# A change to a kernel

A Trainium2 kernel in Tile. Each change is traced through the code before it is run; then its result is given, and at the end why.

## The inputs

From the reference program:

~~~python
D_MODEL = 1024
BATCH = 1
SEQ = 1024
DEPTH = 2
HEAD_DIM = 64
N_HEADS = D_MODEL // HEAD_DIM
D_FF = 4 * D_MODEL
DECAY_LORA = 64
AAA_LORA = 64
GATE_LORA = 160
N_SHIFT_MIX = 6
BLOCK_Q = 128
N_A_LAYERS = DEPTH // 2
N_B_LAYERS = DEPTH - N_A_LAYERS
NORM_EPS = 1e-6
GN_EPS = 64e-5
kernel_name = "rwkv7_fox_yoco_hybrid"
_drawn_inputs = setup_inputs
def setup_inputs(seed: int = 0) -> dict:
    key = jax.random.key(seed)
    ks = iter(jax.random.split(key, 40))
    D, H, N, F = D_MODEL, N_HEADS, HEAD_DIM, D_FF
    nA, nB = N_A_LAYERS, N_B_LAYERS
    nrm = lambda shape, s: s * jax.random.normal(next(ks), shape, jnp.float32)
    gain = lambda shape: 1.0 + nrm(shape, 0.05)
    decay_base = jnp.linspace(-6.5, -1.5, D, dtype=jnp.float32)
    inp = {}
    inp["x"] = jax.random.normal(next(ks), (BATCH, SEQ, D), jnp.float32)
    inp["rwkv_norm_g"] = gain((nA, D))
    inp["rwkv_mu"] = jax.random.uniform(next(ks), (nA, N_SHIFT_MIX, D), jnp.float32)
    inp["rwkv_w_rkv"] = nrm((nA, 3, D, D), D ** -0.5)
    inp["rwkv_w0"] = decay_base[None] + nrm((nA, D), 0.1)
    inp["rwkv_w1"] = nrm((nA, D, DECAY_LORA), D ** -0.5)
    inp["rwkv_w2"] = nrm((nA, DECAY_LORA, D), 0.1 * DECAY_LORA ** -0.5)
    inp["rwkv_a0"] = nrm((nA, D), 0.1)
    inp["rwkv_a1"] = nrm((nA, D, AAA_LORA), D ** -0.5)
    inp["rwkv_a2"] = nrm((nA, AAA_LORA, D), 0.1 * AAA_LORA ** -0.5)
    inp["rwkv_g1"] = nrm((nA, D, GATE_LORA), D ** -0.5)
    inp["rwkv_g2"] = nrm((nA, GATE_LORA, D), GATE_LORA ** -0.5)
    inp["rwkv_k_k"] = 0.85 + nrm((nA, D), 0.05)
    inp["rwkv_k_a"] = 1.0 + nrm((nA, D), 0.05)
    inp["rwkv_r_k"] = nrm((nA, H, N), 0.1)
    inp["rwkv_lnx_w"] = gain((nA, D))
    inp["rwkv_lnx_b"] = nrm((nA, D), 0.02)
    inp["rwkv_w_o"] = nrm((nA, D, D), 0.5 * D ** -0.5)
    inp["kv_norm_g"] = gain((D,))
    inp["kv_w"] = nrm((D, 2 * D + H), D ** -0.5)
    inp["kv_f_bias"] = jax.random.uniform(next(ks), (H,), jnp.float32, 0.5, 3.0)
    inp["k_norm_g"] = gain((H, N))
    inp["attn_norm_g"] = gain((nB, D))
    inp["attn_w_q"] = nrm((nB, D, D), D ** -0.5)
    inp["q_norm_g"] = gain((nB, H, N))
    inp["attn_w_o"] = nrm((nB, D, D), 0.5 * D ** -0.5)
    inp["mlp_norm_g"] = gain((DEPTH, D))
    inp["mlp_w_in"] = nrm((DEPTH, D, F), D ** -0.5)
    inp["mlp_w_out"] = nrm((DEPTH, F, D), 0.5 * F ** -0.5)
    return inp
def setup_inputs(seed=0):
    import zlib
    import numpy as np
    out = dict(_drawn_inputs(seed))
    spreads = {}
    factors = {'rwkv_w1': 8.0,
     'rwkv_w2': 8.0,
     'rwkv_a0': 4.564,
     'rwkv_a1': 4.69,
     'rwkv_a2': 4.699,
     'rwkv_k_k': 4.335,
     'rwkv_k_a': 3.537,
     'rwkv_lnx_w': 4.108,
     'rwkv_lnx_b': 8.0,
     'kv_norm_g': 4.897,
     'k_norm_g': 8.0,
     'attn_norm_g': 8.0,
     'q_norm_g': 8.0}
    for name, (base, spread) in spreads.items():
        noise = np.random.default_rng([zlib.crc32(name.encode()), seed]).standard_normal(out[name].shape)
        drawn = base * np.exp(spread * noise) if base else spread * noise
        out[name] = __import__('jax').numpy.asarray(drawn.astype(out[name].dtype))
    for name, factor in factors.items():
        out[name] = (out[name] * factor).astype(out[name].dtype)
    return out
~~~

## The kernel

This version passes the check below. Parts that the changes do not touch are left out, as marked.

~~~python
import math
from contextlib import ExitStack, contextmanager, nullcontext
import concourse.bass as bass
import concourse.tile as tile
from concourse import mybir
from concourse.masks import make_identity
F32 = mybir.dt.float32
F32R = mybir.dt.float32r
AF = mybir.ActivationFunctionType
ALU = mybir.AluOpType
AX = mybir.AxisListType
PSUM = bass.MemoryType.PSUM
DRAM = bass.MemoryType.DRAM
P = 128
T = 1024
D = 1024
H = 16
N = 64
NK = D // P
C = 64
NCH = T // C
HC = NCH // 2
F = 4096
EXPH = math.exp(-0.5)
# ... lines 25 to 32 stand in the diff
TCKW = dict(schedule_with_timeline_sim=True)
HALF = [slice(0, 64), slice(64, 128)]
ENG = {
    "m0": {"n0": "spss", "n1": "vvvvvvvv", "r": "vsvssvssssssssss", "Bh": "ssssssss", "Bl": "ppppvpvv", "t1":
# ... lines 37 to 48 left out
class K:
    pass
def engine(k, e):
    return {"v": k.nc.vector, "s": k.nc.scalar, "p": k.nc.gpsimd}[e]
def copy_on(k, e, out, x):
    (k.nc.scalar.copy if e == "s" else engine(k, e).tensor_copy)(out, x)
def scale_on(k, e, out, x, col):
    if e == "s":
# ... lines 57 to 74 stand in the diff
    k.ident = cp.tile([P, P], F32, name="ident")
    make_identity(nc, k.ident)
    k.eps = {e: cp.tile([P, 1], F32, name=f"eps{i}") for i, e in enumerate((1e-6, 64e-5))}
    for e, t in k.eps.items():
        nc.vector.memset(t, e)
def load_cols(k, a, pool, which):
# ... lines 81 to 92 left out
    for g, group in list(enumerate(groups))[which:which + 1]:
# ... lines 94 to 100 left out
        tp = k.psB.tile([P, P], F32, tag="psB", name="pc_ps")
# ... lines 102 to 127 left out
def rwkv_keep(k):
    cp, dr = k.const, k.dram
    k.sc = cp.tile([P, NK, NCH], F32, name="sc")
    k.ns2 = cp.tile([P, NK, NCH], F32, name="ns2")
    k.bon = cp.tile([P, NK, H], F32, name="bon")
    k.d_vb = dr.tile([2, T, NK, N], F32, name="d_vb")
    k.d_vh = dr.tile([2, T, NK, N], F32, name="d_vh")
    k.d_KR = dr.tile([NCH, P, NK, 2, C], F32, name="d_KR")
    k.d_BK = dr.tile([NCH, P, NK, 2, C], F32, name="d_BK")
    k.d_N = [dr.tile([2, P, 32, 32], F32, name=f"d_N{i}") for i in range(2)]
    k.d_E = [dr.tile([P, HC, C + 1], F32, name=f"d_E{i}") for i in range(2 * NK)]
    k.d_T = dr.tile([NK * 64, 32, 32], F32, name="d_T")
    k.d_B = dr.tile([NK * 64, 32, 32], F32, name="d_B")
def prep_pools(k, prep, a, lp):
# ... lines 142 to 147 left out
    k.E = [w.tile([P, HC, C + 1], F32, name=f"E{i}") for i in range(2)]
    for E in k.E:
# ... lines 150 to 152 left out
def head_mask(k, pool):
    k.heads = pool.tile([P, 32], F32, name="heads")
    k.nc.gpsimd.memset(k.heads, 0.0)
    for h, hs in enumerate(HALF):
        k.nc.gpsimd.memset(k.heads[hs, h:h + 1], 1.0)
# ... lines 158 to 169 left out
    for h, hs in enumerate(HALF):
        for c in range(2):
            copy(dst[hs, c::2], sums[HALF[c], :, h])
def prep_decay(k, p, hf, lora):
# ... lines 174 to 176 left out
    E = k.E[hf]
    nc.scalar.activation(E[:, :, 1:C + 1], Em, AF.Exp, scale=-0.5 * EXPH)
    nc.scalar.activation(Em, Em, AF.Exp, scale=0.5 * EXPH)
# ... lines 180 to 182 left out
def prep_unit(k, p, hf, pool, kt, decay):
    nc, w = k.nc, k.pw
    cc = slice(HC * hf, HC * hf + HC)
    col = {n: a[:, p:p + 1] for n, a in k.col.items()}
    H3 = [P, HC, C]
    a, E, Em = decay
    kt = kt[:, 512 * hf:512 * hf + 512].rearrange("p (c t) -> p c t", t=C)
    if (2 * p + hf) % 4 < 3:
        KK = pool.tile(H3, F32, tag="v", name="KK", bufs=3)
    else:
        KK = w.tile(H3, F32, tag="KK", name="KK")
    BK = w.tile([P, HC, 2, C], F32, tag="BK", name="BK", bufs=3)
    sq = w.tile(H3, F32, tag="sq", name="sq", bufs=2)
    nc.scalar.activation(sq, kt, AF.Square, scale=col["k_k"])
    nc.vector.scalar_tensor_tensor(KK, kt, col["k_k"], E[:, :, 0:C], op0=ALU.mult, op1=ALU.mult)
    nc.sync.dma_start(k.d_KR[cc, :, p, 0].rearrange("c q t -> q c t"), KK)
    nc.vector.tensor_tensor(Em, kt, Em, op=ALU.mult)
    nc.gpsimd.tensor_scalar(BK[:, :, 0, :], a, 1.0, col["k_kh"], op0=ALU.add, op1=ALU.mult)
    nc.vector.tensor_tensor(BK[:, :, 0, :], Em, BK[:, :, 0, :], op=ALU.mult)
    nc.scalar.activation(a, a, AF.Identity, scale=col["k_ah"], bias=col["k_a1"])
# ... lines 203 to 207 left out
def prep_pair(k, p, units):
# ... lines 209 to 214 left out
    for c in range(NCH):
        for h, hs in enumerate(HALF):
            _, KK, BK = units[c // HC]
            nc.tensor.matmul(np_[h][HALF[c % 2], c // 2], BK[hs, c % HC, 0], KK[hs, c % HC], start=True, stop=True)
    for h in range(2):
        N_ = units[h][1]
        nc.vector.tensor_tensor(N_, np_[h], nt[:, :, h:h + 1].broadcast_to([P, HC, C]), op=ALU.mult)
        u = 2 * (p % 4) + h
        for c in range(2):
            for d in range(2):
                s0 = u % 4 * 32 + (c * 2 + d) * HC
                q = 64 * c + 32 * d
# ... lines 227 to 239 stand in the diff
    cc = slice(HC * hf, HC * hf + HC)
    r = o.rearrange("p (c t) -> p c t", t=C)
    E = E[:, :, 1:C + 1]
    nc.vector.tensor_tensor(E, r, E, op=ALU.mult)
    nc.vector.scalar_tensor_tensor(kt, E, k.col["r_k"][:, p:p + 1], kt, op0=ALU.mult, op1=ALU.mult)
    nc.sync.dma_start(k.d_KR[cc, :, p, 1].rearrange("c q t -> q c t"), E)
    return kt
def prep_inverse(k, b, pool):
# ... lines 248 to 261 left out
    for g in range(2):
        r0 = (2 * b + g) * P
# ... lines 264 to 266 left out
def rec_pools(k, ctx, a):
    nc, tc = k.nc, k.tc
    k.rc = ctx.enter_context(tc.tile_pool(name="rc", bufs=1, reuse_waits="tile"))
    k.rw = ctx.enter_context(tc.tile_pool(name="rw", bufs=2, reuse_waits="tile"))
    k.rw1 = ctx.enter_context(tc.tile_pool(name="rw1", bufs=1, reuse_waits="tile"))
    k.rzz = ctx.enter_context(tc.tile_pool(name="rzz", bufs=2, reuse_waits="tile"))
# ... lines 273 to 276 left out
    k.KRB, k.TT = [], []
    for i in range(2):
        with tc.issue_after(k.gate_end.ins) if i else nullcontext():
            kr = k.rz.tile([P, 2, T], F32, tag=f"KRz{i}", name=f"KRz{i}")
# ... lines 281 to 284 left out
    with tc.issue_after(k.gate_end.ins):
        k.PR = k.rc.tile([P, NK, 2, C], F32, name="PR")
# ... lines 287 to 290 left out
        for kr in range(2):
# ... lines 292 to 294 left out
    k.lnw = k.rc.tile([P, NK, C], F32, name="lnw")
# ... lines 296 to 299 left out
FIRST = 3
def pinned(k, c):
    return k.tc.keep_in_program_order if c < FIRST else lambda x: x
class Pinned:
    def __init__(self, tc):
        self.tc = tc
    def matmul(self, *args, **kw):
        return self.tc.keep_in_program_order(self.tc.nc.tensor.matmul(*args, **kw))
    def transpose(self, *args):
        return self.tc.keep_in_program_order(self.tc.nc.tensor.transpose(*args))
QUART = [slice(0, 32), slice(64, 96)]
LANES = [(slice(0, 32), slice(32, 64)), (slice(64, 96), slice(96, 128))]
def rec_values(k, c):
# ... lines 313 to 326 stand in the diff
    B11 = k.rc.tile([P, NK, 32], F32, tag="B11", name="B11")
    BT2 = k.rc.tile([P, NK // 2, 32], F32, tag="BT2", name="BT2")
    AE = w.tile([P, NK, 2, 2, C], F32, tag="AE", name="AE")
    BKt = w.tile([P, NK, P], F32, tag="BKt", name="BKt")
    return dict(c=c, KR=KR, TT=TT, BK=BK, B11=B11, BT2=BT2, AE=AE, BKt=BKt)
def rec_load_blocks(k, s):
    nc, c, TT, B11, BT2 = k.nc, *(s[n] for n in ("c", "TT", "B11", "BT2"))
# ... lines 334 to 350 stand in the diff
        for ap, hs in zip(aps, HALF):
            k.pe.matmul(ap[:, j], s["BK"][hs, 4 * p4 + j], s["KR"][hs, 4 * p4 + j], start=True, stop=True)
    for h, ap in enumerate(aps):
        pinned(k, s["c"] - 1)(
            k.nc.vector.tensor_tensor(s["AE"][:, 4 * p4:4 * p4 + 4, h], ap, k.mask, op=ALU.mult))
def rec_turn(k, s, p4):
# ... lines 357 to 363 stand in the diff
    O1 = s["O1"] = k.rw1.tile([P, NK // 2, 32], F32, tag="O1", name="O1")
    op = k.psA.tile([P, NK // 2, 32], F32, tag="psA", name="op")
# ... lines 366 to 372 stand in the diff
            pin(nc.vector.tensor_tensor(AE[hs, :, h, 0], KR[hs, :, 0], decays(k, c, h), op=ALU.mult))
    if c > FIRST:
        rec_scale_r(k, s)
def decays(k, c, h):
# ... lines 377 to 383 stand in the diff
        for lanes in LANES:
            q = lanes[p % 2]
# ... lines 386 to 392 stand in the diff
    for p in range(NK):
        for h, hs in enumerate(HALF):
# ... lines 395 to 401 stand in the diff
    if c:
        for p in range(NK):
            for h, hs in enumerate(HALF):
                k.pe.matmul(yp[hs, p], k.PR[:, p, h], Z[:, h, p], start=p == 0, stop=False)
    yield
    sa = k.psC.tile([P, NK, C], F32, tag="psC", name="sa")
    for p in range(NK):
        for h, hs in enumerate(HALF):
            k.pe.matmul(sa[hs, p], s["TT"][:, p, h, :], Ps[:, p], start=True, stop=True)
    for h, hs in enumerate(HALF):
        pinned(k, c)(nc.vector.tensor_tensor(Z[hs, h], sa[hs], k.ns2[hs, :, c:c + 1].broadcast_to([64, NK, C]),
                                             op=ALU.mult))
def rec_state(k, s, Z, Zn, St):
    nc, c = k.nc, s["c"]
    u = k.psC.tile([P, NK, C], F32, tag="psC", name="u")
    for p in range(NK):
        for h, hs in enumerate(HALF):
            k.pe.matmul(u[hs, p], s["BKt"][:, p, hs], Z[:, h, p], start=True, stop=True)
    for h, hs in enumerate(HALF):
        if St is None:
            pinned(k, c)(nc.vector.tensor_copy(Zn[hs, h], u[hs]))
        else:
            pinned(k, c)(nc.vector.tensor_tensor(Zn[hs, h], u[hs], St[hs], op=ALU.add))
    if c == NCH - 2:
# ... lines 426 to 432 stand in the diff
    for p in range(NK):
        for h, hs in enumerate(HALF):
            k.pe.matmul(s["yp"][hs, p], s["AE"][:, p, h, 1, :], Z[:, h, p], start=c == 0 and p == 0,
                        stop=p == NK - 1)
def rec_norm(k, s):
    nc, w, w1, c = k.nc, k.rw, k.rw1, s["c"]
    S3 = [P, NK, C]
# ... lines 440 to 446 stand in the diff
    pin = pinned(k, c)
# ... lines 448 to 454 stand in the diff
def rec_norm2(k, s):
    nc, w, c = k.nc, k.rw, s["c"]
# ... lines 457 to 471 stand in the diff
    pin = pinned(k, s["c"] + 1)
    zp = k.psA.tile([P, NK, C], F32, tag="psA", name="zp")
    for j in range(NK // 2):
        k.pe.transpose(flat(zp[:, 2 * j:2 * j + 2]), flat(s["Y"][:, 2 * j:2 * j + 2]), k.ident)
    z = s["Y"]
# ... lines 477 to 483 stand in the diff
    with ExitStack() as ctx:
        rec_pools(k, ctx, a)
        wop = k.wop = ctx.enter_context(tc.tile_pool(name="r_wo", bufs=1, reuse_waits="tile"))
        wo = {}
        with tc.issue_after(k.gate_end.ins):
            rec_fetch(k, 0)
            cur = rec_load(k, 0)
            Z = rec_values(k, 0)
        def load_wo(i):
            early = i in EARLY
            hi, lo = ((k.woe if early else wop).tile([P, D], F32R, tag=f"wo{2 * ((i + 4) % NK) + j}", name=f"wo{'hl'[j]}{i}")
                      for j in range(2))
            wo[i] = (hi, lo)
            for e in range(1 if early else 2):
                s = slice(0, D) if early else slice(512 * e, 512 * e + 512)
                if not early:
                    raw = wo_raw(k, a, k.rzz, i, 6, tc.keep_in_program_order, s)
                else:
                    if len(k.woraw) <= EARLY.index(i):
                        k.woraw.append(wo_raw(k, a, k.woe, i, 2, tc.keep_in_program_order))
# ... lines 504 to 510 stand in the diff
        ss = k.rc.tile([P, NK], F32, name="ssx")
        def squares():
            while late:
                tt, zl = late.pop(0)
                tc.keep_in_program_order(nc.scalar.activation(zl.rearrange("p a b -> p (a b)"), xt[tt], AF.Square,
# ... lines 516 to 519 left out
        def w_out():
            for tt in range(NK):
                zh, zl = zs[tt]
                for e in range(2):
# ... lines 524 to 537 left out
                    yield
        products = w_out()
        def gate(s, last=None):
            c = s["c"]
            if c % 2 == 0:
                zs.append([k.rzz.tile([P, NK, P], F32R, tag=t, name=t) for t in ("zh", "zl")])
            t = slice(C * (c % 2), C * (c % 2) + C)
            rec_gate(k, s, *(z[:, :, t] for z in zs[c // 2]), last)
# ... lines 546 to 556 stand in the diff
                if hooks == at[0]:
                    loads[i] = load_wo(i)
                if hooks in at:
                    next(loads[i], None)
            hooks += 1
        def prepare(s, parts):
            for x in parts:
                if x in "ab":
                    rec_blocks(k, s, "ab".index(x))
                else:
                    rec_turn(k, s, "tu".index(x))
# ... lines 568 to 576 stand in the diff
        rec_corner(k, cur)
        hook()
        rec_corner2(k, cur)
        St, prev = None, None
        rec_fetch(k, 1)
        nxt, Zn = load(1)
        for c in range(NCH):
            if c + 2 < NCH:
                rec_fetch(k, c + 2)
            n = 24 if c >= 3 else 0
            more = c + 1 < NCH
            if c in XAT:
                i = XAT.index(c)
                xt.append(tile_of(i, F32))
                tc.keep_in_program_order(nc.sync.dma_start(xt[i], a["x"][0, i * P:i * P + P, :]))
            first = c < FIRST
            with tc.high_priority(offset=900):
                solve = rec_solve(k, cur, Z)
# ... lines 595 to 602 stand in the diff
            if more:
                rec_blocks(k, nxt, 0)
                rec_blocks(k, nxt, 1)
            if not first:
                with tc.high_priority(offset=900):
                    next(solve, None)
            def turns():
                for p4 in range(2):
# ... lines 611 to 613 left out
            if more:
                if not first:
                    turns()
                with tc.high_priority(offset=900):
                    St = rec_state(k, cur, Z, Zn, St)
            if not more:
                fill(6)
            squares()
            rec_out(k, cur, Z)
# ... lines 623 to 628 stand in the diff
                rec_norm(k, cur)
                if not first:
                    rec_var(k, cur)
                    rec_norm2(k, cur)
# ... lines 633 to 635 left out
            rec_gate_load(k, cur)
            if prev is not None:
                gate(prev, cur if first else None)
            elif first:
                rec_var(k, cur)
            if first:
                rec_corner2(k, nxt)
            hook()
# ... lines 644 to 651 stand in the diff
            prev, cur, Z = cur, nxt, Zn
            if c + 2 < NCH:
                nxt, Zn = load(c + 2)
# ... lines 655 to 657 left out
        hn = [ae[:, 0], ae[:, 1]] + [k.rw.tile([P, D], F32, tag="BKt", name="hn") for _ in range(2)]
        raw = first_half(k, xt, k.col["mlp_norm_g0"], "spss", "vsvssvss", k.rz, lambda i: [hn[i]],
                         lambda: k.psA.tile([P, 512], F32, tag="psA", name="tp"))
# ... lines 661 to 670 left out
def split(k, pool, src, shape, hi_eng, lo_eng, tag="", dst=None):
    nc = k.nc
    if dst is None:
        hi = pool.tile(shape, F32R, tag="hi" + tag, name="hi" + tag)
        lo = pool.tile(shape, F32R, tag="lo" + tag, name="lo" + tag)
    else:
        hi, lo = dst
# ... lines 678 to 681 left out
    lo_eng.tensor_tensor(lo, src, hi.bitcast(F32), op=ALU.subtract)
    return hi, lo
def load_w(k, ap, shape, q=None, hi_eng=None, lo_eng=None, gain=None):
    nc = k.nc
    raw = k.wp.tile([P, 1024], F32, tag="raw", name="raw", bufs=k.rawb)
# ... lines 687 to 694 left out
    hi = k.wp.tile([P, 1024], F32R, tag="whi", name="whi")
    lo = k.wp.tile([P, 1024], F32R, tag="wlo", name="wlo")
# ... lines 697 to 712 left out
        k.nc.scalar.activation(junk, x, AF.Square, accum_out=ss)
# ... lines 714 to 726 left out
    for kt in range(NK):
        tp = ps_tile()
# ... lines 729 to 748 left out
        nxt = pieces(0)
# ... lines 750 to 767 left out
        raw = k.wp.tile([P, 2, 512], F32, tag="raw", name="raw", bufs=k.rawb)
# ... lines 769 to 773 left out
        return split(k, None, raw, None, nc.scalar, nc.vector, dst=dst)
# ... lines 775 to 788 left out
    nc, tc, pin = k.nc, k.tc, k.tc.keep_in_program_order
# ... lines 790 to 812 left out
        def banks(order, kt=0):
            pools = {"m": (ps, "mm"), "a": (k.psA, "psA"), "b": (k.psB, "psB")}
            return {kt + i: pools[x][0].tile([P, 512], F32, tag=pools[x][1], name="tp") for i, x in enumerate(order)}
# ... lines 816 to 848 left out
        for kt, order in ((0, "aaabmmm"), (7, "a")):
# ... lines 850 to 856 left out
def stage_mix(k, a, right):
    nc, tc = k.nc, k.tc
    rwkv_keep(k)
    with ExitStack() as ctx, ExitStack() as prep:
        hp = ctx.enter_context(tc.tile_pool(name="a_h", bufs=1, reuse_waits="tile"))
        hT = [hp.tile([P, T + 1], F32, name=f"hT{i}") for i in range(NK)]
        k.wp = ctx.enter_context(tc.tile_pool(name="a_w", bufs=3, reuse_waits="tile"))
        k.rawb = 2
        mp = ctx.enter_context(tc.tile_pool(name="a_mix", bufs=8, reuse_waits="tile"))
        tp_ = ctx.enter_context(tc.tile_pool(name="a_t", bufs=2, reuse_waits="tile"))
        ps = ctx.enter_context(tc.tile_pool(name="a_ps", bufs=4, space=PSUM, reuse_waits="tile"))
        k.psA = ctx.enter_context(tc.tile_pool(name="psA", bufs=3, space=PSUM, reuse_waits="tile"))
        k.psB = ctx.enter_context(tc.tile_pool(name="psB", bufs=1, space=PSUM, reuse_waits="tile"))
# ... lines 870 to 881 left out
        lp = prep.enter_context(tc.tile_pool(name="a_l", bufs=1, reuse_waits="tile"))
# ... lines 883 to 885 left out
        live = []
# ... lines 887 to 890 left out
        def emit_k(e, o):
            kt = tp_.tile([P, T], F32, tag="o", name="kt", bufs=3)
# ... lines 893 to 900 left out
            live.append((e, units))
        decays = [prep_decay(k, 0, 0, lora)]
        proj_pairs(k, ps, xk, wr[1], emit_k, nc.vector, k.x_near)
        xr = mix(0)
        while live:
            tick()
        prep.close()
# ... lines 908 to 916 stand in the diff
            nc.scalar.copy(k.bon[:, :, 2 * e:2 * e + 2].rearrange("p (g j) h -> p g j h", j=2),
                           head_sums(k, krs.pop(0), k.pr))
        def emit_r(e, o):
            with tc.high_priority(offset=PRIO):
                r = tp_.tile([P, T], F32, tag="o", name="r", bufs=3)
                for hf in range(2):
                    nc.scalar.copy(r[:, 512 * hf:512 * hf + 512], o[hf])
# ... lines 924 to 936 stand in the diff
        prep_inverse(k, 1, tp_)
        xv = mix(3)
        lnb = k.pi.tile([P, 2, NK, N], F32, name="lnb")
        for h in range(2):
            nc.sync.dma_start(lnb[:, h], a["rwkv_lnx_b"].rearrange("o (p h v) -> h o p v", h=2, v=N)[h].broadcast_to([P, NK, N]))
        def emit_v(g, b, o):
            tv = tp_.tile([P, 2, 4, N], F32, tag="v", name="tv", bufs=3)
            nc.scalar.copy(tv, o.rearrange("t (p h v) -> t h p v", h=2, v=N))
# ... lines 945 to 962 left out
        tile_of = right()
# ... lines 964 to 967 left out
        k.woe = k.wo_early.enter_context(tc.tile_pool(name="r_we", bufs=1, side="right", reuse_waits="tile"))
# ... lines 969 to 972 left out
    raw = tp_.tile([P, NK, P], F32, tag="t", name="l_raw")
# ... lines 974 to 1009 left out
    raw = tp_.tile([P, D], F32, tag="o", name="l_rw", bufs=3)
# ... lines 1011 to 1020 left out
    raw = tp_.tile([P, D], F32, tag="o", name="l_ra", bufs=3)
# ... lines 1022 to 1024 left out
    split(k, None, raw, None, nc.vector, nc.vector, dst=(ah, al))
# ... lines 1026 to 1034 left out
    nc.scalar.activation(flat(t), o, AF.Tanh, scale=0.5)
# ... lines 1036 to 1046 left out
    nc.scalar.activation(flat(t), o, AF.Tanh, scale=0.5, bias=k.col["a0h"][:, p:p + 1])
    return t
def wo_raw(k, a, pool, i, bufs, pin, s=slice(0, D)):
    wv = a["rwkv_w_o"][0].rearrange("(j q h v) e -> j h q v e", q=2, h=2, v=C)
    raw = pool.tile([P, s.stop - s.start], F32, tag="woraw", name="woraw", bufs=bufs)
    for q, hs in enumerate(HALF):
# ... lines 1053 to 1059 left out
    raw = k.wp.tile([P, 1024], F32, tag="raw", name="raw", bufs=2)[:, :32 * NK].rearrange("p (k e) -> p k e", e=32)
    nc.sync.dma_start(raw, g1v[:, :, 128:160])
    w2 = k.wp.tile([P, 1024], F32R, tag="whi", name="whi")[:, :64 * NK].rearrange("p (k e) -> p k e", e=64)
    split(k, None, raw, None, nc.scalar, nc.vector, dst=(w2[:, :, 0:32], w2[:, :, 32:64]))
    ws.append(w2)
    gh, gl, g3 = (tile_of(i, F32R) for i in range(2, 5))
    raws = [k.wp.tile([P, 1024], F32, tag="raw", name="raw", bufs=2) for _ in range(2)]
# ... lines 1067 to 1076 left out
def gate(k, weights, xg, bank, tp_, tile_of):
    nc, pin = k.nc, k.tc.keep_in_program_order
    ws, gh, gl, g3 = weights
    hi0, hi1, lo = (tile_of(i, F32R) for i in range(5, 8))
    hi = [hi0, hi1]
# ... lines 1082 to 1104 left out
    def steps():
        for half in range(2):
            s = slice(512 * half, 512 * half + 512)
            for e in range(NK):
                es = slice(e * P, e * P + P)
                if e % 2 == 0:
                    n = (NK * half + e) // 2
                    t = tile_of(n % 6, F32) if n % 6 < 2 else k.wop.tile([P, D], F32, tag=f"wo{n}", name="gs")
                    t = t.rearrange("p (b t) -> p b t", b=2)
                o = (k.psC if e % 2 else k.psW).tile([P, 512], F32, tag=("psW", "psC")[e % 2], name="gp")
# ... lines 1115 to 1124 stand in the diff
    return {n: ctx.enter_context(k.tc.tile_pool(name="x" + n, bufs=1, reuse_waits="tile")) for n in names.split()}
class Operands:
    def __init__(self, k, pools, gcol, raw, n0, r):
        self.k, self.pools, self.gcol, self.raw, self.n0, self.r, self.X = k, pools, gcol, raw, n0, r, {}
    def tile(self, name, part, dt=F32):
        return self.pools[name].tile([P, NK // 2, 512], dt, tag=part, name=f"x{part}{name}")
# ... lines 1131 to 1150 left out
        raw = self.raw
# ... lines 1152 to 1162 left out
        raw = self.raw
# ... lines 1164 to 1168 left out
        raw = self.raw
# ... lines 1170 to 1174 left out
    raw = {b: pool.tile([P, NK // 2, 512], F32, tag=f"KRz{i}", name="raw") for i, b in enumerate(("B11", "B21"))}
# ... lines 1176 to 1185 left out
def mlp_in(k, a, l, xt, row, z, raw):
    nc, tc, ps = k.nc, k.tc, k.ps
    with ExitStack() as ctx:
        def pool(name):
            return ctx.enter_context(tc.tile_pool(name=name, bufs=2, reuse_waits="tile"))
# ... lines 1191 to 1197 left out
        lo, hi = slice(0, NK // 2), slice(NK // 2, NK)
        T1, T2 = slice(0, 512), slice(512, 1024)
        X = Operands(k, xp, k.col[f"mlp_norm_g{l}"], raw, "vsvs", "svsvsvsv")
        def load(pr, place=None):
            w = []
            for h in range(2):
                if place:
                    t = place(h).rearrange("p (k f) -> p k f", f=P)
                else:
                    t = mp["w"].tile([P, NK, P], F32, tag=f"w{h}", name=f"w{h}")
                f0 = pr * P + h * (F // 2)
                nc.sync.dma_start(t, wi[:, :, f0:f0 + P])
                w.append(t)
            return {"A11": w[0][:, lo], "A12": w[0][:, hi], "A21": w[1][:, lo], "A22": w[1][:, hi]}
# ... lines 1212 to 1315 left out
        for pr in range(2, F // 256):
# ... lines 1317 to 1324 left out
        pin(k.nc.scalar.activation(junk, d, AF.Square, accum_out=SS[g][:, h, t:t + 1]))
# ... lines 1326 to 1332 left out
    r0 = 256 * q + F // 2 * (name[1] == "2")
# ... lines 1334 to 1341 left out
def mlp_out(k, a, l, xt, row, out, norm, first, mid=None, early=None):
# ... lines 1343 to 1349 left out
        U, V = ([t[:, i] for t in UV] for i in range(2))
        SS, late = {}, []
        def load(pool, n, ap):
            t = p[pool].tile([P, 2, 512], F32, tag=pool, name=pool, bufs=n)
            with tc.high_priority(offset=PRIO):
                tc.keep_in_program_order(nc.sync.dma_start(t, ap))
            return t
# ... lines 1357 to 1466 left out
    raw = pool.tile([P, NK, H], F32, tag="wf", name="wf", bufs=1)
# ... lines 1468 to 1471 left out
    split(k, None, raw, None, nc.vector, nc.vector, dst=(S[:, :, 0:H], S[:, :, 32:32 + H]))
    z = pool.tile([P, T], F32, tag="C", name="z", bufs=3)[:H]
    e_ = pool.tile([P, T], F32, tag="C", name="e_", bufs=3)[:H]
    fb = k.f_bias
    lo, hi = range(NK // 2), range(NK // 2, NK)
# ... lines 1477 to 1499 left out
    cs = pool.tile([P, T], F32, tag="C", name="cs", bufs=3)[:H]
    nc.vector.tensor_tensor_scan(cs, e_, z, 0.0, op0=ALU.mult, op1=ALU.add)
# ... lines 1502 to 1515 left out
    U, V = (p2.tile([P, 2, 512], F32, tag=t, name=t, bufs=1) for t in ("U", "V"))
# ... lines 1517 to 1540 left out
        C = None if an in ("A11", "S1", "S2") else pool().tile([P, 2, 512], F32, tag="C", name="C", bufs=3)
# ... lines 1542 to 1570 left out
def stage_qkv(k, a, xt, xs, raw, p0, W, late):
    nc, tc, ps = k.nc, k.tc, k.ps
    with ExitStack() as ctx:
# ... lines 1574 to 1586 left out
        def heads_T(dst, gcol, f0):
# ... lines 1588 to 1600 left out
            def emit(fh, th, Cb, wait=4, normed=False):
# ... lines 1602 to 1613 left out
                later.append([wait, turn])
# ... lines 1615 to 1633 left out
        pin = tc.keep_in_program_order
# ... lines 1635 to 1656 left out
        def leave(th, o):
            if th:
                C2 = k.rz.tile([P, 2, 2, 512], F32, tag="KRz0", name="C")
            C = [C2[:, fh] if th else pool.tile([P, 2, 512], F32, tag="C", name="C", bufs=3) for fh in range(2)]
            for t in range(4):
                for fh in range(2):
                    nc.scalar.copy(C[fh][:, t // 2, 256 * (t % 2):256 * (t % 2) + 256], o[t][:, 256 * fh:256 * fh + 256])
            emit.norm(C)
            for fh in range(2):
                emit(fh, th, C[fh], 5 + th, True)
# ... lines 1667 to 1686 left out
def stage_attention(k, a, op):
    nc, tc = k.nc, k.tc
    A, B = [], []
    with ExitStack() as ctx:
        lp, pp, vp, dp, bp, kp, kk = (ctx.enter_context(tc.tile_pool(name="t_" + n, bufs=b, reuse_waits="tile"))
# ... lines 1692 to 1698 left out
        raws = [kp.tile([P, T], F32, tag="raw", name="raw", bufs=4) for _ in range(4)]
# ... lines 1700 to 1735 left out
                    tp = ps_t.tile([P, 4, P], F32, tag="tp", name="tp")
# ... lines 1737 to 1757 left out
                tp = ps_t.tile([P, 4, P], F32, tag="tp", name="smT")[:, 0]
# ... lines 1759 to 1762 left out
                R = kp.tile([P, T], F32, tag="raw", name="R", bufs=4)
# ... lines 1764 to 1768 left out
                    wo = kp.tile([P, D], F32, tag="raw", name="aw", bufs=4)
# ... lines 1770 to 1774 left out
                A.append([op.tile([P, T], F32R, name=f"{x}a{p}") for x in ("hi", "lo")])
                for h in range(2):
                    hs = slice(512 * h, 512 * h + 512)
                    R = ps_t.tile([P, 4, P], F32, tag="tp", name="R")
# ... lines 1779 to 1782 left out
        def load(p, pin=lambda x: x):
            cs = slice(p * P, p * P + P)
            V = vp.tile([P, NK, P], F32, tag="V", name="V")
            K1, K2 = ([kk.tile([P, T], F32R, tag=f"K{i}{j}", name=f"K{i}{j}") for j in range(2)] for i in (1, 2))
            Q = [kp.tile([P, T], F32R, tag=f"Q{j}", name=f"Q{j}") for j in range(2)]
            bias, diag = [], []
            SM = sp.tile([P, 2, NK], F32, tag="SM", name="SM", bufs=2)
            o = vp.tile([P, T], F32, tag="o", name="o")
            us = []
            for blocks in UNITS:
                u = K()
                u.p, u.pair, u.V, u.o, u.blocks = p, (Q, K1, K2, SM, bias, diag), V, o, blocks
                us.append(u)
            yield us
            def raw(src, j):
                t = raws.pop() if raws else kp.tile([P, T], F32, tag="raw", name="raw", bufs=4)
                for r in J:
                    nc.sync.dma_start(t[r], src[p * P + j * 64:p * P + j * 64 + 64, :])
                return t
            x = {}
            for j in range(2):
                x[0, j] = raw(k.d_k, j)
                b = bp.tile([P, T], F32, tag="b", name="b")
                nc.sync.dma_start(b, k.d_c[2 * p + j:2 * p + j + 1, :].broadcast_to([P, T]))
                bias.append(b)
            nc.sync.dma_start(V, k.d_v[:, cs].rearrange("(b t) e -> t b e", t=P))
            for j in range(2):
                x[1, j] = raw(k.d_r, j)
            for j in range(2):
                t = x[0, j]
                pin(nc.scalar.copy(K1[j], t))
                nc.gpsimd.tensor_tensor(K2[j], t, K1[j].bitcast(F32), op=ALU.subtract)
                yield
            for j in range(2):
                t, other = x[1, j], J[1 - j]
                pin(nc.scalar.copy(Q[j], t))
                pin(nc.vector.tensor_tensor(Q[j][other], t[other], Q[j][other].bitcast(F32), op=ALU.subtract))
                dg = dp.tile([P, T], F32, tag="d", name="dg")
                nc.gpsimd.affine_select(out=dg.rearrange("p (b t) -> p b t", t=P),
                                        in_=bias[j].rearrange("p (b t) -> p b t", t=P),
                                        pattern=[[0, NK], [-1, P]], compare_op=ALU.is_ge, fill=-1.0e30,
                                        base=0, channel_multiplier=1)
                diag.append(dg)
                yield
# ... lines 1827 to 1864 left out
            raw = rp.tile([P, D], F32, tag="raw", name="awraw", bufs=2)
# ... lines 1866 to 1926 left out
            xp = xs.enter_context(tc.tile_pool(name="xr", bufs=1, side="right", reuse_waits="tile"))
# ... lines 1928 to 1931 left out
        xt, raw = stage_recurrence(k, a, k.right, steps)
# ... lines 1933 to 1936 left out
        raw, q0 = {}, []
# ... lines 1938 to 1980 left out
~~~

## The check

Each version is built for the chip and then run in the instruction-level simulator with its race detector on. The run must end, and the outputs must be finite and agree with the reference within bounds. A version can fail by a data race, a semaphore race, a deadlock, NaN or inf, wrong values, a read of memory that it has not written, or a refusal by the build. The simulator fills memory that was never written with NaN and refuses most reads of bytes that still belong to an earlier tile. Tile gives a tile its slot at its first write; tiles of one tag take their slots in the order in which the code first writes them, while other ready work may be reordered; a deadlock over slots is found when the kernel is built. The race detector takes semaphore waits and drains, with what follows from them, as order. Queue order serves between TensorE's matmuls and transposes, except in the row-tile case below; on another engine it does not order a compute instruction's write after an earlier compute instruction's read, whatever the distance. It also counts as data races, when nothing orders them, two engines on one PSUM bank and 32-partition quadrant, reads included; two matmuls from different row tiles of one tiling mode into one bank and quadrant; and two Pool instructions in which different Q7 cores both read or both write the same 16 partitions, the cores being counted from each operand's start partition. A wait on an engine's compute instruction covers its earlier compute instructions. Most reads of SBUF or PSUM bytes last written under another tensor's name are refused, padding included.

## Change 1, to the kernel above

~~~diff
--- before.py
+++ after.py
@@ -25,8 +25,8 @@
 PRIO = 3000
 AHEAD = 2
 XAT = (2, 4, 6, 8, 10, 12, 13, 14)
-WO = {1: (0, 1), 2: (0, 3), 3: (3, 5), 0: (5, 11, 24, 31), 4: (9, 16, 25, 32), 5: (14, 20, 27, 34), 6: (18, 23, 29, 35),
-      7: (19, 28, 30, 37)}
+WO = {1: (0, 1), 2: (0, 3), 3: (3, 5), 0: (5, 9, 18, 25), 4: (7, 13, 20, 27), 5: (9, 16, 23, 30), 6: (13, 19, 26, 32),
+      7: (16, 23, 28, 34)}
 EARLY = [1, 2, 3]
 GS = (2, 2, 1, 1, 1, 2, 1,  0, 0, 0, 0, 0, 2, 0,  0, 0, 0, 0, 0, 2, 0,  0, 0, 0, 0, 0, 2, 0)
 GP = 2 * PRIO
@@ -57,18 +57,17 @@
         k.nc.scalar.mul(out, x, col)
     else:
         engine(k, e).tensor_scalar(out, x, col, None, op0=ALU.mult)
-def rsqrt_small(k, pool, out, x, scale, eps, tag="", pin=lambda x: x, vpin=None):
+def rsqrt_small(k, pool, out, x, scale, eps, tag="", pin=lambda x: x):
     nc = k.nc
     shape = list(x.shape)
     v = pool.tile(shape, F32, tag="rs_v" + tag, name="rs_v")
     t = pool.tile(shape, F32, tag="rs_t" + tag, name="rs_t")
     pin(nc.scalar.activation(t, x, AF.Ln, scale=scale, bias=k.eps[eps][0:shape[0]]))
-    vpin = vpin or pin
-    vpin(nc.vector.tensor_scalar(v, x, -0.5 * scale, -0.5 * eps, op0=ALU.mult, op1=ALU.add))
+    pin(nc.vector.tensor_scalar(v, x, -0.5 * scale, -0.5 * eps, op0=ALU.mult, op1=ALU.add))
     pin(nc.scalar.activation(out, t, AF.Exp, scale=-0.5))
-    vpin(nc.vector.tensor_tensor(v, v, out, op=ALU.mult))
-    vpin(nc.vector.tensor_tensor(v, v, out, op=ALU.mult))
-    vpin(nc.vector.scalar_tensor_tensor(out, v, 1.5, out, op0=ALU.add, op1=ALU.mult))
+    pin(nc.vector.tensor_tensor(v, v, out, op=ALU.mult))
+    pin(nc.vector.tensor_tensor(v, v, out, op=ALU.mult))
+    pin(nc.vector.scalar_tensor_tensor(out, v, 1.5, out, op0=ALU.add, op1=ALU.mult))
 def make_consts(k):
     nc = k.nc
     cp = k.const
@@ -227,13 +226,14 @@
                 nc.sync.dma_start(k.d_N[p // 4][u // 4, s0:s0 + HC].rearrange("c i t -> i c t"),
                                   N_[q:q + 32, :, 32 * d:32 * d + 32])
     beside(nc.gpsimd.tensor_copy, k.ns2[:, p], nt)
-def prep_receptance(k, p, hf):
+def prep_receptance(k, p, hf, q=None):
+    q = q or k.nc.sync
     cc = slice(HC * hf, HC * hf + HC)
     E = k.pr.tile([P, HC, C + 1], F32, tag="Er", name="Er", bufs=4)
-    k.nc.sync.dma_start(E, k.d_E[2 * p + hf])
-    kt = k.pr.tile([P, HC, C], F32, tag="kr", name="kr", bufs=8)
+    q.dma_start(E, k.d_E[2 * p + hf])
+    kt = k.pr.tile([P, HC, C], F32, tag="kr", name="kr", bufs=10)
     for h, hs in enumerate(HALF):
-        k.nc.sync.dma_start(kt[hs], k.d_BK[cc, hs, p, 1 - h].rearrange("c q t -> q c t"))
+        q.dma_start(kt[hs], k.d_BK[cc, hs, p, 1 - h].rearrange("c q t -> q c t"))
     return E, kt
 def receptance(k, p, hf, o, E, kt):
     nc = k.nc
@@ -313,14 +313,15 @@
     nc = k.nc
     Z = k.rc.tile([P, 2, NK, C], F32, tag="Z", name="Z", bufs=2)
     for h in range(2):
-        nc.sync.dma_start(Z[HALF[1 - h], h], k.d_vh[h, c * C:c * C + C])
+        pinned(k, c - 2)(nc.sync.dma_start(Z[HALF[1 - h], h], k.d_vh[h, c * C:c * C + C]))
         if c == 0:
             nc.gpsimd.memset(Z[HALF[h], h], 0.0)
     return Z
 def rec_fetch(k, c):
     KR, BK = k.KRB[c % 2]
-    k.nc.sync.dma_start(KR, k.d_KR[c])
-    k.nc.sync.dma_start(BK, k.d_BK[c])
+    pin = pinned(k, c - 2)
+    pin(k.nc.sync.dma_start(KR, k.d_KR[c]))
+    pin(k.nc.sync.dma_start(BK, k.d_BK[c]))
 def rec_load(k, c):
     nc, w = k.nc, k.rw
     (KR, BK), TT = k.KRB[c % 2], k.TT[c % 2]
@@ -334,17 +335,19 @@
     dT = k.d_T.rearrange("(p r) m t -> r m p t", r=64)
     dB = k.d_B.rearrange("(p r) t m -> r t p m", r=64)
     r0, r1 = ([32 * h + (2 * (c % 2) + d) * HC + c // 2 for h in range(2)] for d in range(2))
+    pin = pinned(k, c - 2)
     for h in range(2):
-        nc.sync.dma_start(B11[QUART[h]], dB[r0[h]])
+        pin(nc.sync.dma_start(B11[QUART[h]], dB[r0[h]]))
+    yield
     for h in range(2):
         for j in range(2):
-            nc.sync.dma_start(BT2[LANES[h][j]], dT[r1[h]][:, j::2])
+            pin(nc.sync.dma_start(BT2[LANES[h][j]], dT[r1[h]][:, j::2]))
     for h in range(2):
         for d, r in ((0, r0[h]), (1, r1[h])):
             q = 64 * h + 32 * d
-            nc.sync.dma_start(TT[q:q + 32, :, h, 32 * d:32 * d + 32], dT[r])
-    for q in QUART:
-        nc.gpsimd.tensor_tensor(B11[q], B11[q], k.ns2[q, :, c:c + 1].broadcast_to([32, NK, 32]), op=ALU.mult)
+            pin(nc.sync.dma_start(TT[q:q + 32, :, h, 32 * d:32 * d + 32], dT[r]))
+    if not 0 < c <= FIRST:
+        rec_scale_b(k, s)
 def rec_blocks(k, s, p4):
     aps = [k.psA.tile([P, 4, 2, C], F32, tag="psA", name="ap") for _ in HALF]
     for j in range(4):
@@ -357,7 +360,7 @@
     tp = k.psA.tile([P, 4, P], F32, tag="psA", name="tp")
     for j in range(4):
         k.pe.transpose(tp[:, j], s["BK"][:, 4 * p4 + j].rearrange("p b t -> p (b t)"), k.ident)
-    k.nc.scalar.copy(s["BKt"][:, 4 * p4:4 * p4 + 4], tp)
+    pinned(k, s["c"] - 1)(k.nc.scalar.copy(s["BKt"][:, 4 * p4:4 * p4 + 4], tp))
 def rec_corner(k, s):
     nc, c = k.nc, s["c"]
     AE, KR = s["AE"], s["KR"]
@@ -366,7 +369,7 @@
     for p in range(NK):
         for h, q in enumerate(QUART):
             k.pe.matmul(op[LANES[h][p % 2], p // 2], AE[q, p, h, 0, 32:64], s["B11"][q, p], start=True, stop=True)
-    nc.scalar.copy(O1, op)
+    pinned(k, c - 1)(nc.scalar.copy(O1, op))
     if c:
         pin = pinned(k, c - 1)
         for h, hs in enumerate(HALF):
@@ -377,7 +380,12 @@
     return k.sc[HALF[h], :, c - 1:c].broadcast_to([64, NK, C])
 def rec_scale_r(k, s):
     for h, hs in enumerate(HALF):
-        k.nc.gpsimd.tensor_tensor(k.PR[hs, :, h], s["KR"][hs, :, 1], decays(k, s["c"], h), op=ALU.mult)
+        pinned(k, s["c"] - 1)(k.nc.gpsimd.tensor_tensor(k.PR[hs, :, h], s["KR"][hs, :, 1], decays(k, s["c"], h), op=ALU.mult))
+def rec_scale_b(k, s):
+    c, B11 = s["c"], s["B11"]
+    for q in QUART:
+        pinned(k, c - 1)(k.nc.gpsimd.tensor_tensor(B11[q], B11[q], k.ns2[q, :, c:c + 1].broadcast_to([32, NK, 32]),
+                                                   op=ALU.mult))
 def rec_corner2(k, s):
     op2 = k.psA.tile([P, NK // 2, 32], F32, tag="psA", name="op2")
     for p in range(NK):
@@ -386,7 +394,7 @@
             k.pe.matmul(op2[q, p // 2], s["O1"][q, p // 2], s["BT2"][q, p // 2], start=True, stop=True)
     for h, lanes in enumerate(LANES):
         for j, q in enumerate(lanes):
-            k.nc.scalar.copy(s["TT"][QUART[h], j::2, h, 32:64], op2[q])
+            pinned(k, s["c"] - 1)(k.nc.scalar.copy(s["TT"][QUART[h], j::2, h, 32:64], op2[q]))
 def rec_solve(k, s, Z):
     nc, c = k.nc, s["c"]
     pp = k.psC.tile([P, NK, C], F32, tag="psC", name="pp")
@@ -395,7 +403,7 @@
             k.pe.matmul(pp[hs, p], s["AE"][:, p, h, 0, :], Z[:, h, p], start=True, stop=True)
     Ps = k.rw1.tile([P, NK, C], F32, tag="Ps", name="Ps")
     if c:
-        nc.scalar.copy(Ps, pp)
+        pinned(k, c)(nc.scalar.copy(Ps, pp))
     else:
         pinned(k, c)(nc.vector.tensor_copy(Ps, pp))
     yp = s["yp"] = k.psY.tile([P, NK, C], F32, tag="psY", name="yp")
@@ -426,7 +434,8 @@
         return None
     Sn = k.rw1.tile([P, NK, C], F32, tag="St", name="St")
     for h, hs in enumerate(HALF):
-        nc.gpsimd.tensor_tensor(Sn[hs], Zn[hs, h], k.sc[hs, :, c:c + 1].broadcast_to([64, NK, C]), op=ALU.mult)
+        pinned(k, c)(nc.gpsimd.tensor_tensor(Sn[hs], Zn[hs, h], k.sc[hs, :, c:c + 1].broadcast_to([64, NK, C]),
+                                             op=ALU.mult))
     return Sn
 def rec_out(k, s, Z):
     c = s["c"]
@@ -440,7 +449,7 @@
     cs = slice(c * C, c * C + C)
     V = w1.tile(S3, F32, tag="Vh", name="Vh")
     for h in range(2):
-        nc.sync.dma_start(V[HALF[h]], k.d_vb[h, cs])
+        pinned(k, c)(nc.sync.dma_start(V[HALF[h]], k.d_vb[h, cs]))
     yp = s["yp"]
     Y = s["Y"] = w.tile(S3, F32, tag="Y", name="Y")
     m = w.tile([P, NK], F32, tag="m", name="m")
@@ -448,7 +457,7 @@
     pin(nc.vector.tensor_reduce(m, yp, axis=AX.X, op=ALU.add))
     pin(nc.vector.scalar_tensor_tensor(Y, m.unsqueeze(2).broadcast_to(S3), -1.0 / C, yp, op0=ALU.mult, op1=ALU.add))
     sq = s["sq"] = w1.tile(S3, F32, tag="ysq", name="ysq")
-    nc.scalar.activation(sq, Y, AF.Square)
+    pin(nc.scalar.activation(sq, Y, AF.Square))
     s["V"], s["var"] = V, w.tile([P, NK], F32, tag="var", name="var")
 def rec_var(k, s):
     pinned(k, s["c"])(k.nc.vector.tensor_reduce(s["var"], s["sq"], axis=AX.X, op=ALU.add))
@@ -457,15 +466,15 @@
     S3 = [P, NK, C]
     Y, pin = s["Y"], pinned(k, c)
     rs = w.tile([P, NK], F32, tag="rsd", name="rsd")
-    rsqrt_small(k, w, rs, s["var"], 1.0 / C, 64e-5, vpin=pin)
+    rsqrt_small(k, w, rs, s["var"], 1.0 / C, 64e-5, pin=pin)
     pin(nc.vector.tensor_tensor(Y, Y, rs.unsqueeze(2).broadcast_to(S3), op=ALU.mult))
-    nc.gpsimd.tensor_tensor(Y, Y, k.lnw, op=ALU.mult)
-    nc.gpsimd.tensor_tensor(Y, Y, s["V"], op=ALU.add)
+    pin(nc.gpsimd.tensor_tensor(Y, Y, k.lnw, op=ALU.mult))
+    pin(nc.gpsimd.tensor_tensor(Y, Y, s["V"], op=ALU.add))
 def rec_gate_load(k, s):
     c = s["c"]
     if c % 2 == 0:
         k.g2 = k.rw.tile([P, NK, 2 * C], F32, tag="g", name="g")
-        k.nc.sync.dma_start(k.g2, k.d_g.rearrange("(p f) t -> f p t", f=P)[:, :, c * C:(c + 2) * C])
+        pinned(k, c)(k.nc.sync.dma_start(k.g2, k.d_g.rearrange("(p f) t -> f p t", f=P)[:, :, c * C:(c + 2) * C]))
     s["g"] = k.g2[:, :, C * (c % 2):C * (c % 2) + C]
 def rec_gate(k, s, zhi, zlo, last):
     nc = k.nc
@@ -477,7 +486,7 @@
     pin(nc.vector.tensor_tensor(z, zp, s["g"], op=ALU.mult))
     if last is not None:
         rec_var(k, last)
-    nc.scalar.copy(zhi, z)
+    pin(nc.scalar.copy(zhi, z))
     pin(nc.vector.tensor_tensor(zlo, z, zhi.bitcast(F32), op=ALU.subtract))
 def stage_recurrence(k, a, tile_of, gates):
     nc, tc = k.nc, k.tc
@@ -504,7 +513,7 @@
                     raw = k.woraw[EARLY.index(i)]
                 yield
                 tc.keep_in_program_order(nc.scalar.copy(hi[:, s], raw))
-                nc.gpsimd.tensor_tensor(lo[:, s], raw, hi[:, s].bitcast(F32), op=ALU.subtract)
+                tc.keep_in_program_order(nc.gpsimd.tensor_tensor(lo[:, s], raw, hi[:, s].bitcast(F32), op=ALU.subtract))
                 if e == 0 and not early:
                     yield
         xt, zs, late = [], [], []
@@ -546,11 +555,15 @@
         def fill(n):
             for _ in range(n):
                 next(products, None)
-        hooks, loads = 0, {}
+        hooks, loads, left = 0, {}, []
         def hook():
             nonlocal hooks
             for _ in range(GS[hooks] if hooks < len(GS) else 0):
-                next(gates, None)
+                leave = next(gates, None)
+                if leave and hooks < 7:
+                    leave()
+                elif leave:
+                    left.append(leave)
             if hooks == 9:
                 tc.keep_in_program_order(nc.scalar.preload_act_table_set("natural_log_exp_and_others"))
             for i, at in WO.items():
@@ -568,9 +581,11 @@
                 hook()
         def load(c):
             s = rec_load(k, c)
-            rec_load_blocks(k, s)
+            for _ in rec_load_blocks(k, s):
+                pass
             return s, rec_values(k, c)
-        rec_load_blocks(k, cur)
+        for _ in rec_load_blocks(k, cur):
+            pass
         prepare(cur, "atbu")
         hook()
         hook()
@@ -595,8 +610,12 @@
                 next(solve)
             if c == FIRST:
                 rec_norm2(k, prev)
+            if c <= FIRST:
+                while left:
+                    left.pop(0)(pin=pinned(k, c))
             if first:
                 rec_scale_r(k, nxt)
+                rec_scale_b(k, nxt)
                 next(solve, None)
                 if prev is not None:
                     rec_norm2(k, prev)
@@ -623,6 +642,9 @@
             if more:
                 rec_corner(k, nxt)
                 if first:
+                    coming = rec_load(k, c + 2)
+                    blocks = rec_load_blocks(k, coming)
+                    next(blocks)
                     turns()
                 hook()
             with tc.issue_after(k.gate_end.ins) if c == 0 else nullcontext():
@@ -644,8 +666,9 @@
             hook()
             fill((20 if more else 18) * n // 24)
             if first:
+                next(blocks, None)
                 prev, cur, Z = cur, nxt, Zn
-                nxt, Zn = load(c + 2)
+                nxt, Zn = coming, rec_values(k, c + 2)
                 continue
             if more:
                 rec_corner2(k, nxt)
@@ -908,9 +931,9 @@
         k.pi = prep.enter_context(tc.tile_pool(name="pi", bufs=1, reuse_waits="tile"))
         rpool = ExitStack()
         k.pr = rpool.enter_context(tc.tile_pool(name="pr", bufs=1, reuse_waits="tile"))
-        head_mask(k, k.pr)
         with tc.high_priority(offset=GP):
-            loads = [prep_receptance(k, 0, hf) for hf in range(2)]
+            head_mask(k, k.pr)
+            loads = [prep_receptance(k, e, hf, nc.gpsimd) for e in range(2) for hf in range(2)]
         prep_inverse(k, 0, tp_)
         krs = []
         def bonus(e):
@@ -924,13 +947,13 @@
                 kr = []
                 for hf in range(2):
                     kr.append(receptance(k, e, hf, r[:, 512 * hf:512 * hf + 512], *loads.pop(0)))
-                    if e + 1 < NK:
+                    if 0 < e < NK - 1:
                         loads.append(prep_receptance(k, e + 1, hf))
-                if len(krs) == 2:
-                    bonus(e - 2)
+                if len(krs) == 3:
+                    bonus(e - 3)
                 krs.append(kr)
         proj_pairs(k, ps, xr, wr[0], emit_r, nc.vector)
-        for e in (NK - 2, NK - 1):
+        for e in range(NK - 3, NK):
             bonus(e)
         rpool.close()
         vp = prep.enter_context(tc.tile_pool(name="a_v", bufs=1, reuse_waits="tile"))
@@ -1115,10 +1138,11 @@
                 for i, (x, y) in enumerate(((gh[:, es], hi0[:, s]), (gl[:, es], hi0[:, s]), (gh[:, es], lo[:, s]),
                                             (g3[0:96, es], hi1[0:96, s]))):
                     k.pe.matmul(o, x, y, start=i == 0, stop=i == 3)
-                nc.scalar.copy(t[:, e % 2], o)
-                if e % 2:
-                    nc.sync.dma_start(k.d_g[(e - 1) * P:(e + 1) * P, s].rearrange("(b p) t -> p b t", p=P), t)
-                yield e % 2
+                def leave(t=t, e=e, o=o, s=s, pin=lambda x: x):
+                    pin(nc.scalar.copy(t[:, e % 2], o))
+                    if e % 2:
+                        pin(nc.sync.dma_start(k.d_g[(e - 1) * P:(e + 1) * P, s].rearrange("(b p) t -> p b t", p=P), t))
+                yield leave
     return steps()
 SEVEN = [("A11", "B11"), ("A12", "B21"), ("S2", "T2"), ("S1", "T1"), ("S3", "T3"), ("A22", "T4"), ("S4", "B22")]
 def operand_pools(k, ctx, names):
~~~

### Trace

1. Hunks in order.
- `WO`: later hook numbers become earlier; touches tags `woraw`, `wo0`..`wo9`.
- `rsqrt_small`: `vpin` dropped, ScalarE steps take `pin`.
- `prep_receptance`: queue argument; tag `kr` goes from 8 to 10 buffers.
- `rec_values`, `rec_fetch`: DMAs pinned.
- `rec_load_blocks`: becomes a generator, with B11 loads, a yield, then BT2 and TT; the B11 scaling moves to `rec_scale_b`.
- `rec_turn`, `rec_corner`, `rec_scale_r`, `rec_corner2`, `rec_solve`, `rec_state`, `rec_norm`, `rec_norm2`, `rec_gate_load`, `rec_gate`: more pins.
- `load_wo`: the Pool subtraction is pinned.
- `hook`: `leave` runs at once for `hooks < 7`, otherwise it goes into `left`.
- Loop: `left` is emptied after `next(solve)`; `rec_scale_b(nxt)` added; `coming` is loaded after `rec_corner`.
- Stage mix: `head_mask` under priority, four early loads on Pool, bonus lag of 3.
- `gate.steps`: the PSUM copy and d_g store sit in `leave`; the matmuls stay in the step.

2. `kr` count. The preload holds e=0 and e=1, four tiles, and `Er` has 4 buffers. At e=0 nothing is appended. At e=1 one pop precedes each append, so `Er` never exceeds 4. Loads for e+1 are appended for e=1..6, which gives 2..7, 16 in all, against 16 pops. Just before `bonus(e - 3)` at e=3, pairs 0 to 4 are live: 10 tiles in 10 buffers. At e=7, bonus(4) runs, then the tail runs 5, 6, 7. The counts close. The growth is 2 tiles of 2 KiB; the pool total cannot be formed from the printed lines.

3. Pool-queue loads. They read d_E and d_BK, written before `prep.close()`. They are plain fp32 DRAM-to-SBUF copies, with no cast or transpose, so the software path is legal. A `kt[hs]` load is 64 × 8 runs of 256 bytes, a small descriptor load. `heads` gets a full memset, then two column memsets, all in trace order on one tile.

4. B11, one buffer. Does B11(c+2) arrive before B11(c+1) is read? `next(blocks)` stands after `rec_corner(k, nxt)`, the last reader of B11(nxt). BT2(c+2) and TT(c+2) come in the second part, after `rec_corner2(k, nxt)` and after the `sa` products of cur. Scaling: c=0 inside the loader; c=1, 2, 3 by `rec_scale_b(k, nxt)` at c=0, 1, 2, ahead of `rec_corner(k, nxt)`; c=4 in the loader at the end of trip 2. Each is scaled exactly once.

5. WO schedule. Load i=6 has tags wo4 and wo5. It fetches raw at hook 13 and first writes hi/lo at hook 19. Load i=5 (wo2, wo3) writes at 16, i=4 (wo0, wo1) at 13, i=0 (wo8, wo9) at 9. At most about four `woraw` tiles are live in six. The last piece falls at hook 34, earlier than the former 37, so products see the weights no later.

6. Hook numbering. `prepare(cur, "atbu")` gives hooks 0..3, two more are 4 and 5, and the one after `rec_corner` is 6. `GS` is grouped by sevens, which matches seven hooks a trip: trip 0 has 7..13, trip 1 has 14..20, trip 2 has 21..27. Some hook calls are in lines left out, so the seven rests on this grouping. Non-zero entries after 6: hook 12 (trip 0), hook 19 (trip 1), hook 26 (trip 2), two steps each. Steps 0..9 leave at once; steps 10..15 are deferred.

7. PSUM for the deferred steps. Step 11 fills a `psC` tile at hook 12. In trip 1, `next(solve)` writes `pp`, also `psC`, before `left.pop(0)`. With two `psC` buffers this passes. With one, pp waits for the copy in `leave`, which is pinned behind the Ps copy, and the build would stall. The bufs of `psC` are in lines left out, so this stays open. `psW` has no product before trip 3's fill, since n is 0 until then.

8. SBUF for the deferred steps: where is `t` first written? Only in `leave`, by `pin(nc.scalar.copy(t[:, e % 2], o))`. Formerly that write was in the step itself.
- Hook 12: steps 10, 11, half 1, e=2, 3, n=(8+2)//2=5, tag wo5. `leave` runs in trip 1 before hook 14; load i=6 writes wo5 at hook 19. The order is kept.
- Hook 19: steps 12, 13, e=4, 5, n=6, n % 6 = 0, so `t = tile_of(0, F32)`. `leave` runs in trip 2.
- Hook 26: n=7, `tile_of(1, F32)`; `leave` runs in trip 3.

9. Who else takes `tile_of(0, F32)`? `XAT = (2, 4, ...)`: at c=2, i=0, the loop does `xt.append(tile_of(i, F32))` and a pinned DMA of x into `xt[0]`. That block stands before `solve = rec_solve(...)` and `next(solve)`, and the drain of `left` stands after them. So the first write of xt[0] is traced ahead of the first write of gate tile n=6. Before the change the n=6 copy was at hook 19 in trip 1, ahead of trip 2. For n=7 the x load is at c=4 and `leave` at c=3, so that pair keeps its order.

10. Consequence for slot 0. Slots go at first write, in code order within a tag. xt[0] takes the slot first. Gate tile n=6 must then wait until xt[0] is released, which needs all its accessors, among them `squares`, the product additions and `first_half`, all far later. The n=6 copy runs with `pin=pinned(k, 2)`, and 2 < FIRST, so it is kept in program order on ScalarE. Later pinned ScalarE work, such as the Square over `xt[tt]` in `squares`, is behind it. xt[0]'s release waits for that Square, the Square for the n=6 copy, the copy for the slot. That is a cycle. Without the pin the d_g rows for tokens 512 to 1023 would still be missing at c=8 through the same slot.

11. `tile_of` itself is in a part left out. Its use for gate weights (2..4) and `hi0`, `hi1`, `lo` (5..7) in F32R and then for xt in F32 under the same index indicates one slot per index. If it gave one shared tile instead, the late copy would overwrite x and values would be wrong.

12. Remaining pins: `V` and `ysq` keep last readers ahead of the next first write, and `Y` and `g` have two buffers, so their pins follow trace order. The d_g half for tokens 0..511 is complete at hook 6, before `rec_gate_load` at c=0.

13. Weighing. The slot inversion on `tile_of(0)` at trip 2 is fixed by trace order and is met when the kernel is built. The possible `psC` stall leads to the same kind of failure. The forecast is a deadlock over slots; wrong values are the weaker alternative.

Verdict before the run: it deadlocks (chance of passing: 8 in 100).

### Result

The version deadlocked.

~~~text
DeadlockException: Deadlock detected!
Tile xt0_4517 (needed by I-4584, InstTensorCopy from kernel.py::1142) is waiting for a slot of tag 'x0' of pool 'xr' (bufs=1); all of that tag's slots are held by xt0_4546.
If the tiles on a line above must be live at the same time, raise bufs= for their tag or give some of them another tag.
  line 2000, in kernel: with tile.TileContext(nc, **TCKW) as tc:
~~~

## Trying a fix

Steps 9 and 10 found this fault: `xt0_4517`, needed by copy `I-4584`, is gate tile n=6, and `xt0_4546`, holding tag `x0`, is `xt[0]`. A repair must drain `left` before the x load; moving the `XAT` block leaves the drain where the change put it.

~~~diff
--- before.py
+++ after.py
@@ -601,8 +601,4 @@
             n = 24 if c >= 3 else 0
             more = c + 1 < NCH
-            if c in XAT:
-                i = XAT.index(c)
-                xt.append(tile_of(i, F32))
-                tc.keep_in_program_order(nc.sync.dma_start(xt[i], a["x"][0, i * P:i * P + P, :]))
             first = c < FIRST
             with tc.high_priority(offset=900):
@@ -614,4 +610,8 @@
                 while left:
                     left.pop(0)(pin=pinned(k, c))
+            if c in XAT:
+                i = XAT.index(c)
+                xt.append(tile_of(i, F32))
+                tc.keep_in_program_order(nc.sync.dma_start(xt[i], a["x"][0, i * P:i * P + P, :]))
             if first:
                 rec_scale_r(k, nxt)
~~~

At c=2 both n=6 copies and their store now precede the first write of `xt[0]`, so the x load waits only for earlier work. Tile n=7 still drains at c=3, before `xt[1]` at c=4. No printed line between the two places reads `xt`, and no tile is added. A `psC` stall or a later fault hidden by the first remains possible, but the message names neither; passing is likely. Chance of passing: 81 in 100.

The patched version passed the check.

The patched version passed the simulator's check and was not run on a chip. The patch cures the fault and keeps the change's pins and deferral; it gives up the place of the x loads ahead of `next(solve)` in the code, in every `XAT` trip. "A repair must drain `left` before the x load" is too strong: a separate slot for the gate tile would also remove this inversion, if SBUF has room for it.

## Why change 1 failed

The rule comes from the check's text: a slot is given at the first write, in the code's order within a tag. The passing kernel was protected because `nc.scalar.copy(t[:, e % 2], o)` ran inside the step, at hook 19, before trip 2. The patch puts that order back while leaving the copy deferred.

On a chip. The build stops while the instructions are being ordered, so no program exists and nothing reaches a chip.

The trace in hindsight. The verdict before the run was right. Step 9 decided it, with step 8 for the tile and step 10 for the consequence.

One detail is loose in step 12: "The d_g half for tokens 0..511 is complete at hook 6". `GS` begins 2, 2, 1, 1, 1, 2, so nine steps are done after hook 5 and the eight steps of half 0 end at hook 5, one hook earlier than the step names; its conclusion stands.

Step 6 rested on the grouping of `GS`, step 7 on unseen `psC` bufs, and step 11 on an unseen `tile_of`. The message settles step 11: tag `x0`, `bufs=1`, two separate tiles. The patched version keeps the order `next(solve)` then `left.pop(0)`, so the stall feared in step 7 does not occur. The exact cycle of step 10 stays likely.

To carry over. When a tile's first write is moved to a later place in the code, such as a deferred closure, list every other tile of that tag and check which is first written between the old place and the new one, and whether its release waits for the moved write, above all where the tag has one buffer and the writes are pinned in program order.
